# A change to a kernel

A Trainium2 kernel in Tile. Each change is traced through the code before it is run; then its result is given, and at the end why.

## The inputs

From the reference program:

~~~python
D_MODEL = 1024
BATCH = 1
SEQ = 1024
DEPTH = 1
D_MIX = D_MODEL
D_A = D_MIX // 2
D_B = D_MIX - D_A
N_HEADS_A = 4
HEAD_DIM_A = D_A // N_HEADS_A
CHUNK = 128
N_GROUPS_B = 4
GROUP_DIM_B = D_B // N_GROUPS_B
D_IN = 3 * D_A + 2 * D_B
EPS = 1e-6
kernel_name = "hybrid_gmlp_fnet_encoder_layer"
_first_inputs = setup_inputs
_narrow_inputs = setup_inputs
_drawn_inputs = setup_inputs
def setup_inputs(seed: int = 0) -> dict:
    key = jax.random.key(seed)
    ks = jax.random.split(key, 16)
    f32 = jnp.float32
    x = jax.random.normal(ks[0], (BATCH, SEQ, D_MODEL), f32)
    pre_g = 1.0 + 0.02 * jax.random.normal(ks[1], (DEPTH, D_MODEL), f32)
    post_g = 1.0 + 0.02 * jax.random.normal(ks[2], (DEPTH, D_MODEL), f32)
    w_in = jax.random.normal(ks[3], (DEPTH, D_MODEL, D_IN), f32) * D_MODEL ** -0.5
    ln_g = 1.0 + 0.02 * jax.random.normal(ks[4], (DEPTH, D_A), f32)
    ln_b = 0.02 * jax.random.normal(ks[5], (DEPTH, D_A), f32)
    w_s = jax.random.normal(ks[6], (DEPTH, N_HEADS_A, CHUNK, CHUNK), f32) * CHUNK ** -0.5
    b_s = 0.02 * jax.random.normal(ks[7], (DEPTH, N_HEADS_A, CHUNK), f32)
    w_f = jax.random.normal(ks[8], (DEPTH, N_GROUPS_B, GROUP_DIM_B, GROUP_DIM_B), f32) * GROUP_DIM_B ** -0.5
    b_f = 0.02 * jax.random.normal(ks[9], (DEPTH, N_GROUPS_B, GROUP_DIM_B), f32)
    w_out = jax.random.normal(ks[10], (DEPTH, D_MIX, D_MODEL), f32) * D_MIX ** -0.5
    return {"x": x, "pre_g": pre_g, "post_g": post_g, "w_in": w_in,
            "ln_g": ln_g, "ln_b": ln_b, "w_s": w_s, "b_s": b_s,
            "w_f": w_f, "b_f": b_f, "w_out": w_out}
def setup_inputs(seed=0):
    import zlib
    import numpy as np
    out = dict(_first_inputs(seed))
    spreads = {}
    factors = {}
    for name, (base, spread) in spreads.items():
        noise = np.random.default_rng([zlib.crc32(name.encode()), seed]).standard_normal(out[name].shape)
        drawn = base * np.exp(spread * noise) if base else spread * noise
        out[name] = __import__('jax').numpy.asarray(drawn.astype(out[name].dtype))
    for name, factor in factors.items():
        out[name] = (out[name] * factor).astype(out[name].dtype)
    return out
def setup_inputs(seed=0):
    out = dict(_narrow_inputs(seed))
    wider = {'post_g': 4.42, 'ln_g': 7.21, 'ln_b': 6.11, 'b_s': 6.78, 'b_f': 4.28}
    for name, times in wider.items():
        mean = out[name].mean()
        out[name] = (mean + times * (out[name] - mean)).astype(out[name].dtype)
    return out
def setup_inputs(seed=0):
    import zlib
    import numpy as np
    out = dict(_drawn_inputs(seed))
    spreads = {}
    factors = {}
    for name, (base, spread) in spreads.items():
        noise = np.random.default_rng([zlib.crc32(name.encode()), seed]).standard_normal(out[name].shape)
        drawn = base * np.exp(spread * noise) if base else spread * noise
        out[name] = __import__('jax').numpy.asarray(drawn.astype(out[name].dtype))
    for name, factor in factors.items():
        out[name] = (out[name] * factor).astype(out[name].dtype)
    return out
~~~

## The kernel

This version passes the check below.

~~~python
from contextlib import ExitStack
import concourse.bass as bass
import concourse.tile as tile
from concourse import mybir
from concourse.masks import make_identity
from concourse._compat import with_exitstack
F32 = mybir.dt.float32
F32R = mybir.dt.float32r
AF = mybir.ActivationFunctionType
ALU = mybir.AluOpType
PE = mybir.EngineType.PE
P = 128
S = 1024
D = 1024
KT = D // P
EPS = 1e-6
WARM = 8
LOAD_HALF = 1
FOLD_AT = (0, 1, 3, 4, 5, 7, 8, 10)
WZ_AT = (2, 6)
GATE_AT = (2, 4, 6, 8)
Z_AT = (3, 5, 6, 7, 9, 10, 12, 13)
DFT_AT = (14, 15, 16, 17)
FOURIER_AT = (16, 17, 18, 20)
RSQRT2 = 0.7071067811865476
@with_exitstack
def encoder_layer_kernel(
    ctx: ExitStack,
    tc: tile.TileContext,
    x0: bass.AP,
    xT: bass.AP,
    x: bass.AP,
    w_nat: bass.AP,
    w_fea: bass.AP,
    w_out: bass.AP,
    w_sT: bass.AP,
    w_f: bass.AP,
    b_s: bass.AP,
    post_g: bass.AP,
    dft: bass.AP,
    out: bass.AP,
):
    nc = tc.nc
    big = ctx.enter_context(tc.tile_pool(name="big", bufs=1))
    con = ctx.enter_context(tc.tile_pool(name="con", bufs=1))
    sm = ctx.enter_context(tc.tile_pool(name="sm", bufs=4))
    ps = ctx.enter_context(tc.tile_pool(name="ps", bufs=8, space=bass.MemoryType.PSUM))
    NS = 40
    def slot(name, shape=(P, 1024), dt=F32):
        return big.tile(list(shape), dt, tag="S", name=name, bufs=NS)
    tmp = raw_slot = slot
    def quad(name, shape, dt=F32):
        return big.tile(list(shape), dt, tag="Q", name=name, bufs=2)
    def bank(name):
        return ps.tile([P, 512], F32, tag="ps", name=name)
    def split(src, hi, lo, hi_on_act=True):
        if hi_on_act:
            nc.scalar.copy(hi, src)
        else:
            nc.vector.tensor_copy(hi, src)
        nc.vector.tensor_tensor(lo, src, hi.bitcast(F32), op=ALU.subtract)
    def mm3(o, lh, ll, rh, rl, start, stop, **kw):
        nc.tensor.matmul(o, lh, rh, start=start, stop=False, **kw)
        nc.tensor.matmul(o, lh, rl, start=False, stop=False, **kw)
        nc.tensor.matmul(o, ll, rh, start=False, stop=stop, **kw)
    head = slot("head")
    wv0 = raw_slot("wv0")
    head0 = con.tile([P, 276], F32, name="head0")
    vec_sb = head0[:, 0:20]
    nc.sync.dma_start(head0, x0[:, 0:276])
    nc.sync.dma_start(wv0[:, 0:512], w_nat[1, 0])
    nc.sync.dma_start(head[:, 256:1024], x0[:, 276:1044])
    pre_g, ln_g, b_f, ln_b = (vec_sb[:, a:b] for a, b in ((0, 8), (8, 12), (12, 16), (16, 20)))
    ones = con.tile([P, P], F32, name="ones")
    nc.vector.memset(ones, 1.0)
    ones_r = con.tile([P, P], F32R, name="ones_r")
    nc.scalar.copy(ones_r, ones)
    expo = con.tile([P, 8], F32, name="expo")
    nc.gpsimd.memset(expo, -0.5)
    eps = con.tile([P, 1], F32, name="eps")
    nc.gpsimd.memset(eps, EPS)
    ident = con.tile([P, P], F32, name="ident")
    make_identity(nc, ident)
    def rsqrt(dst, src):
        nc.gpsimd.tensor_tensor(dst, src, expo[:, 0:src.shape[1]], op=ALU.pow)
    pe_order = tc.manual_schedule(engines={PE})
    ctx.enter_context(pe_order)
    warm = bank("warm")
    for i in range(WARM):
        nc.tensor.matmul(warm[:, 0:P], ones, ones, start=True, stop=True)
    halves = [slice(0, 512), slice(512, 1024)]
    hh, hl, wv = [], [], []
    sq = tmp("sq")
    xs = {}
    def square(kt):
        if kt == 0:
            nc.scalar.activation(sq[:, 0:256], head0[:, 20:276], AF.Square)
            nc.scalar.activation(sq[:, 256:1024], head[:, 256:1024], AF.Square)
        else:
            sq1 = tmp(f"sq{kt}")
            nc.scalar.activation(sq1, xs[kt], AF.Square)
            nc.vector.tensor_tensor(sq, sq, sq1, op=ALU.add)
    wvh = quad("wvh", (P, 8, 512), F32R)
    for kt in range(KT):
        if kt == 0:
            xr, pg = head, pre_g[:, 0:1]
        else:
            xr = raw_slot(f"xr{kt}")
            nc.sync.dma_start(xr, xT[kt - 1])
            pg = pre_g[:, kt:kt + 1]
        if kt % 2 == 0:
            wr = wv0 if kt == 0 else raw_slot(f"wv{kt}")
            wv.append((wvh[:, kt:kt + 2], slot(f"wvl{kt}", (P, 2, 512), F32R)))
        wrv = wr.rearrange("p (k n) -> p k n", k=2)[:, kt % 2]
        wh, wl = (t[:, kt % 2] for t in wv[-1])
        if kt > 0:
            nc.sync.dma_start(wrv, w_nat[1, kt])
        h = slot(f"hh{kt}", dt=F32R)
        l = slot(f"hl{kt}", dt=F32R)
        hh.append(h)
        hl.append(l)
        if kt == 0:
            split(wrv, wh, wl, hi_on_act=False)
        for sl in ([slice(0, 256), slice(256, 640), slice(640, 1024)] if kt == 0 else [slice(0, 1024)]):
            src = head0[:, 20:276] if kt == 0 and sl.start == 0 else xr[:, sl]
            nc.scalar.activation(h[:, sl], src, AF.Copy, scale=pg)
            nc.vector.scalar_tensor_tensor(l[:, sl], src, pg, h[:, sl].bitcast(F32), op0=ALU.mult, op1=ALU.subtract)
        if kt > 0:
            split(wrv, wh, wl)
        if kt > 0:
            square(kt - 1)
        xs[kt] = xr
    square(KT - 1)
    sqh = tmp("sqh", dt=F32R)
    sql = tmp("sql", dt=F32R)
    split(sq, sqh, sql)
    def chunk(t, c):
        return t[:, c * P:(c + 1) * P]
    def row_sum(o, hi, lo, sl):
        nc.tensor.matmul(o, ones_r, hi[:, sl], start=True, stop=False)
        nc.tensor.matmul(o, ones_r, lo[:, sl], start=False, stop=True)
    rcol = con.tile([P, 8], F32, name="rcol")
    msq = con.tile([P, 8], F32, name="msq")
    R = slot("R")
    Rq = [sm.tile([P, 512], F32, tag="t", name=f"Rq{i}", bufs=4) for i in range(2)]
    def stat_rows(i):
        prow = bank(f"prow{i}")
        row_sum(prow, sqh, sql, halves[i])
        nc.scalar.copy(Rq[i], prow)
    def diagonal(o, t, scale):
        nc.vector.scalar_tensor_tensor(sm.tile([P, P], F32, name="junk", bufs=1), t, scale, ident, op0=ALU.mult, op1=ALU.mult, accum_out=o)
    def stat_finish():
        for i in range(8):
            diagonal(msq[:, i:i + 1], chunk(Rq[i // 4], i % 4), 1.0 / D)
        nc.vector.tensor_scalar_add(msq, msq, EPS)
        rsqrt(rcol, msq)
    def rstd_row():
        for i, sl in enumerate(halves):
            r = R[:, sl]
            nc.scalar.activation(r, Rq[i], AF.Abs_reciprocal_sqrt, bias=eps, scale=1.0 / D)
            t = sm.tile([P, 512], F32, tag="t", name=f"newton{i}", bufs=4)
            nc.vector.tensor_tensor(t, r, r, op=ALU.mult)
            nc.vector.scalar_tensor_tensor(t, Rq[i], D * EPS, t, op0=ALU.add, op1=ALU.mult)
            nc.vector.tensor_scalar(t, t, -0.5 / D, 1.5, op0=ALU.mult, op1=ALU.add)
            nc.vector.tensor_tensor(r, r, t, op=ALU.mult)
    v = quad("v", (P, 8, 512))
    def v_finish(c, pv):
        vt = v[:, c]
        nc.scalar.activation(vt, pv, AF.Gelu, scale=rcol[:, c:c + 1])
        st = sm.tile([P, 6], F32, name="st")
        nc.vector.bn_stats(st, vt)
        mv = sm.tile([P, 2], F32, name="mv")
        nc.vector.bn_aggr(mv, st)
        ve = sm.tile([P, 1], F32, name="ve")
        nc.vector.tensor_scalar_add(ve, mv[:, 1:2], EPS)
        rs = sm.tile([P, 1], F32, name="rs")
        rsqrt(rs, ve)
        nb = sm.tile([P, 1], F32, name="nb")
        nc.vector.scalar_tensor_tensor(nb, mv[:, 0:1], -1.0, rs, op0=ALU.mult, op1=ALU.mult)
        nc.scalar.activation(vt, vt, AF.Identity, scale=rs, bias=nb)
    def v_step(pv, c, kt):
        wh, wl = (t[:, kt % 2] for t in wv[kt // 2])
        mm3(pv, chunk(hh[kt], c), chunk(hl[kt], c), wh, wl, kt == 0, kt == KT - 1)
    wz = []
    acc = con.tile([P, 260], F32, name="acc")
    h512 = con.tile([P, KT], F32, name="h512")
    def wz_load(i):
        wr = raw_slot(f"wz{i}")
        wrv = wr.rearrange("p (k n) -> p k n", k=2)
        nc.sync.dma_start(wrv, w_nat[0, 2 * i:2 * i + 2].rearrange("k p n -> p k n"))
        fw = tmp(f"fw{i}", (P, 2, 512))
        w4 = wrv.rearrange("p k (g c) -> p k g c", g=4)
        e4 = fw[:, :, 0:260].rearrange("p k (g c) -> p k g c", g=4)
        o4 = fw[:, :, 260:512].rearrange("p k (g c) -> p k g c", g=4)
        a, b = w4[:, :, :, 1:64], w4[:, :, :, 127:64:-1]
        nc.vector.tensor_tensor(e4[:, :, :, 1:64], a, b, op=ALU.add)
        nc.vector.tensor_tensor(o4, a, b, op=ALU.subtract)
        nc.vector.tensor_copy(e4[:, :, :, 0:65:64], w4[:, :, :, 0:65:64])
        for k in range(2):
            kt = 2 * i + k
            h5 = h512[:, kt:kt + 1]
            nc.vector.tensor_tensor(h5, hh[kt].bitcast(F32)[:, 512:513], hl[kt].bitcast(F32)[:, 512:513], op=ALU.add)
            if kt == 0:
                nc.vector.tensor_scalar_mul(acc, fw[:, k, 0:260], h5)
            else:
                nc.vector.scalar_tensor_tensor(acc, fw[:, k, 0:260], h5, acc, op0=ALU.mult, op1=ALU.add)
        t = slot(f"wzh{i}", (P, 2, 512), F32R), slot(f"wzl{i}", (P, 2, 512), F32R)
        split(fw, *t)
        wz.append(t)
    wsTb = slot("wsTb", (P, 2, 512))
    ws_sb, Tb = wsTb[:, 0], wsTb[:, 1]
    wfcs = slot("wfcs")
    wf_sb, cs_sb = wfcs[:, 0:512], wfcs[:, 512:641]
    def const_load():
        nc.sync.dma_start(ws_sb, w_sT)
        nc.sync.dma_start(Tb, b_s.broadcast_to([P, 512]))
        nc.sync.dma_start(cs_sb, dft[:, 780:909])
        nc.sync.dma_start(wf_sb, w_f)
    def feature_load(f):
        wr = raw_slot(f"wf{f}r")
        nc.sync.dma_start(wr, w_fea[f])
        wh = slot(f"wf{f}h", dt=F32R)
        wl = slot(f"wf{f}l", dt=F32R)
        split(wr, wh, wl)
        return wh, wl
    pvs = [bank(f"pv{c}") for c in range(7)]
    for cs in (range(2), range(2, 5), range(5, 7)):
        for term in range(3):
            for c in cs:
                nc.tensor.matmul(pvs[c], chunk((hl if term == 2 else hh)[0], c), wv[0][term == 1][:, 0], start=term == 0, stop=False)
    for kt in range(1, KT):
        for c in range(7):
            v_step(pvs[c], c, kt)
            if kt == KT - 1:
                v_finish(c, pvs[c])
            if (kt, c) in ((5, 6), (6, 2)):
                stat_rows(kt - 5)
        if kt == 6:
            stat_finish()
            rstd_row()
            wq = [feature_load(0)]
            wz_load(0)
            const_load()
            wq.append(feature_load(1))
            wz_load(1)
    pv = bank("pv7")
    for kt in range(KT):
        v_step(pv, 7, kt)
    v_finish(7, pv)
    pz = []
    folds = {}
    def z_fold(kt):
        hs = tmp(f"hs{kt}")
        nc.sync.dma_start(hs, xT[kt - 1] if kt else x0[:, 20:1044])
        nc.vector.scalar_tensor_tensor(hs, hs, pre_g[:, kt:kt + 1], R, op0=ALU.mult, op1=ALU.mult)
        sd = tmp(f"sd{kt}", (P, 2, 4, P))
        hv = hs.rearrange("p (b a) -> p a b", a=8)
        for i, op in enumerate((ALU.add, ALU.subtract)):
            nc.vector.tensor_tensor(sd[:, i, 1:4], hv[:, 1:4], hv[:, 7:4:-1, ::-1], op=op)
            nc.vector.tensor_tensor(sd[:, i, 0, 1:P], hs[:, 4:512:4], hs[:, 1020:512:-4], op=op)
            nc.vector.tensor_copy(sd[:, i, 0, 0:1], hs[:, 0:1])
        folds[kt] = tmp(f"fh{kt}", (P, 2, 4, P), F32R), tmp(f"fl{kt}", (P, 2, 4, P), F32R)
        split(sd, *folds[kt])
    def z_step(kt):
        if kt == 0:
            pz.extend(bank(f"pz{t}") for t in range(4))
        fh, fl = folds[kt]
        wh, wl = (t[:, kt % 2] for t in wz[kt // 2])
        for t in range(4):
            for i, cs in enumerate((slice(0, 260), slice(260, 512))):
                for j, (l, r) in enumerate(((fh, wh), (fh, wl), (fl, wh))):
                    nc.tensor.matmul(pz[t][:, cs], l[:, i, t], r[:, cs], start=kt == 0 and i == 0 and j == 0, stop=kt == KT - 1 and i == 1 and j == 2, skip_group_check=True)
    z = []
    def z_evac():
        nc.vector.tensor_scalar_mul(acc, acc, R[:, 512:513])
        zu = slot("zu", (P, 2, 4, P), F32R)
        zr = [slot(f"zr{i}", (P, 2, 4, P)) for i in range(2)]
        z.extend([zu, zr[0][:, 0], zr[0][:, 1], zr[1][:, 0]])
        for t in range(4):
            for cs, c0, c1 in ((slice(0, 260), 0, 65), (slice(260, 512), 65, P)):
                pv = pz[t][:, cs].rearrange("p (g c) -> p g c", g=4)
                if t == 0:
                    split(pv, zu[:, 0, :, c0:c1], zu[:, 1, :, c0:c1])
                else:
                    nc.scalar.copy(z[t][:, :, c0:c1], pv)
    Z = []
    def dft_group(g):
        H = tmp(f"H{g}", (P, 10, 65))
        T = tmp(f"T{g}", (P, 10, 65))
        Zm = tmp(f"Zm{g}", (P, 8, 65))
        pa, pb = bank(f"pa{g}"), bank(f"pb{g}")
        def mm(o, lhsT, c0, c1, first, last):
            nc.tensor.matmul(o, lhsT, dft_sb[:, c0:c1], start=first, stop=last, skip_group_check=True)
        zu = z[0]
        mm3(pa[:, 0:260], zu[:, 0, g], zu[:, 1, g], du[:, 0], du[:, 1], True, False, skip_group_check=True)
        mm(pa[0:65, 0:260].rearrange("p (m r k) -> p m r k", m=2, r=2)[:, :, 0], acc[:, g * 65:g * 65 + 65], 650, 780, False, False)
        mm(pa[:, 260:390], z[2][:, g], 390, 520, False, True)
        mm(pb[:, 0:130], z[1][:, g], 260, 390, True, False)
        mm(pb[:, 130:260], z[3][:, g], 520, 650, False, True)
        nc.scalar.copy(H[:, 0:6], pa[:, 0:390].rearrange("p (a k) -> p a k", a=6))
        nc.scalar.copy(H[:, 6:10], pb[:, 0:260].rearrange("p (a k) -> p a k", a=4))
        def tt(o, a, b, op):
            nc.vector.tensor_tensor(o, a, b, op=op)
        def stt(o, n, c, e):
            nc.vector.scalar_tensor_tensor(o, n, c, e, op0=ALU.mult, op1=ALU.add)
        tt(T[:, 0:2], H[:, 6:8], H[:, 8:10], ALU.add)
        tt(T[:, 2:4], H[:, 6:8], H[:, 8:10], ALU.subtract)
        h, t, q = H[64:P], T[64:P], Zm[64:P]
        tt(t[:, 4:6], h[:, 1:4:2], h[:, 5:3:-1], ALU.add)
        tt(t[:, 6:8], h[:, 1:4:2], h[:, 5:3:-1], ALU.subtract)
        tt(t[:, 8], t[:, 3], t[:, 0], ALU.add)
        tt(t[:, 9], t[:, 3], t[:, 0], ALU.subtract)
        tt(q[:, 0:7:6], t[:, 4:8:2], t[:, 1:3], ALU.add)
        tt(q[:, 4:1:-2], t[:, 4:8:2], t[:, 1:3], ALU.subtract)
        stt(q[:, 7:0:-6], t[:, 8:10], RSQRT2, t[:, 5:8:2])
        stt(q[:, 3:6:2], t[:, 8:10], -RSQRT2, t[:, 5:8:2])
        h, t, q = H[0:65], T[0:65], Zm[0:65]
        tt(t[:, 4:6], h[:, 0:3:2], h[:, 4:6], ALU.add)
        tt(t[:, 6:8], h[:, 0:3:2], h[:, 4:6], ALU.subtract)
        tt(t[:, 8], t[:, 1], t[:, 2], ALU.add)
        tt(t[:, 9], t[:, 1], t[:, 2], ALU.subtract)
        tt(q[:, 0:3:2], t[:, 4:8:2], t[:, 0:4:3], ALU.add)
        tt(q[:, 4:7:2], t[:, 4:8:2], t[:, 0:4:3], ALU.subtract)
        stt(q[:, 1:4:2], t[:, 8:10], RSQRT2, t[:, 5:8:2])
        stt(q[:, 5:8:2], t[:, 8:10], -RSQRT2, t[:, 5:8:2])
        zs = slot(f"Z{g}", (P, 2, 8, 65), F32R)
        split(Zm, zs[:, 0], zs[:, 1])
        Z.append(zs)
    cw = {}
    def channel_split():
        wfs = slot("wfs", (P, 2, 512), F32R)
        css = slot("css", (P, 2, P), F32R)
        split(wf_sb, wfs[:, 0], wfs[:, 1])
        split(cs_sb[:, 0:P], css[:, 0], css[:, 1])
        split(dft_sb[:, 0:260], du[:, 0], du[:, 1])
        cw["w"], cw["c"] = wfs, css
    def channel_dft():
        ch = slot("cwh", (P, 2, 512), F32R)
        cl = slot("cwl", (P, 2, 512), F32R)
        pc = bank("pc")
        mm3(pc, cw["c"][:, 0], cw["c"][:, 1], cw["w"][:, 0], cw["w"][:, 1], True, True)
        split(pc, ch[:, 0], cl[:, 0])
        for t in (ch, cl):
            nc.vector.tensor_scalar_mul(t[:, 1], t[:, 0].bitcast(F32), cs_sb[:, 128:129])
        cw["m"] = ch, cl
    def gate_bias():
        pt = bank("pt")
        row_sum(pt, wss[:, 0], wss[:, 1], slice(0, 512))
        for hd in range(4):
            sl = slice(hd * P, (hd + 1) * P)
            nc.vector.scalar_tensor_tensor(Tb[:, sl], pt[:, sl], ln_b[:, hd:hd + 1], Tb[:, sl], op0=ALU.mult, op1=ALU.add)
    wss = slot("wss", (P, 2, 512), F32R)
    split(ws_sb, wss[:, 0], wss[:, 1])
    def feature_tile(f, epilogue):
        wh, wl = wq[f]
        for half, sl in enumerate(halves):
            pf = bank(f"pf{f}{half}")
            for kt in range(KT):
                ks = slice(kt * P, (kt + 1) * P)
                mm3(pf, wh[:, ks], wl[:, ks], hh[kt][:, sl], hl[kt][:, sl], kt == 0, kt == KT - 1)
            if 2 * f + half in FOURIER_AT:
                fourier_group(FOURIER_AT.index(2 * f + half))
            epilogue(half, sl, pf)
            if half == LOAD_HALF and f + 2 < 12:
                wq.append(feature_load(f + 2))
            after(2 * f + half)
    Bf = []
    def fourier_group(g):
        if g == 0:
            Bf.append(quad("mixB", (P, 4, S)))
        Bg = Bf[0][:, g].rearrange("p (k n) -> p k n", k=8)
        gs = slice(g * P, (g + 1) * P)
        ch, cl = cw["m"]
        for half in range(2):
            ks = slice(half * 4, half * 4 + 4)
            po = [bank(f"po{g}{half}{i}") for i in range(2)]
            for i in range(2):
                mm3(po[i][:, 0:260], ch[:, i, gs], cl[:, i, gs], Z[g][:, 0, ks], Z[g][:, 1, ks], True, True)
            p0, p1 = (p[:, 0:260].rearrange("p (k n) -> p k n", k=4) for p in po)
            nc.scalar.activation(Bg[:, ks, 0:65], p0, AF.Identity, bias=b_f[:, g:g + 1])
            lo = 4 - half * 4
            rev = Bg[:, lo:lo + 4, 127:64:-1][:, ::-1, :]
            nc.vector.tensor_scalar_add(rev, p1[:, :, 1:64], b_f[:, g:g + 1])
    U = quad("mixA", (P, 4, S))
    def gate_head(hd):
        hs = slice(hd * P, (hd + 1) * P)
        tb = Tb[:, hs].unsqueeze(1).broadcast_to([P, 4, P])
        for half, sl in enumerate(halves):
            pg = bank(f"pg{hd}{half}")
            for i in range(4):
                c = half * 4 + i
                nc.tensor.matmul(pg[:, i * P:(i + 1) * P], v[:, c, hs], ws_sb[:, hs], start=i == 0, stop=i == 3, skip_group_check=True)
            t = sm.tile([P, 512], F32, tag="t", name="gate", bufs=4)
            nc.vector.scalar_tensor_tensor(t.rearrange("p (c n) -> p c n", c=4), pg.rearrange("p (c n) -> p c n", c=4), ln_g[:, hd:hd + 1], tb, op0=ALU.mult, op1=ALU.add)
            nc.vector.tensor_tensor(U[:, hd, sl], U[:, hd, sl], t, op=ALU.mult)
    def u_epilogue(f):
        def run(half, sl, pf):
            t = sm.tile([P, 512], F32, tag="t", name="t", bufs=4)
            nc.vector.tensor_tensor(t, pf, R[:, sl], op=ALU.mult)
            nc.scalar.activation(U[:, f, sl], t, AF.Gelu)
        return run
    def g_epilogue(src):
        def run(half, sl, pf):
            t = sm.tile([P, 512], F32, tag="t", name="t", bufs=4)
            nc.vector.tensor_tensor(t, pf, R[:, sl], op=ALU.mult)
            nc.scalar.activation(t, t, AF.Silu)
            m = src()[:, sl]
            nc.vector.tensor_tensor(m, t, m, op=ALU.mult)
        return run
    gate_at = GATE_AT
    z_at = Z_AT
    dft_sb = slot("dft_sb", (P, 780))
    du = slot("du", (P, 2, 260), F32R)
    def after(i):
        if i == gate_at[0]:
            gate_bias()
        for kt in range(KT):
            if FOLD_AT[kt] == i:
                z_fold(kt)
        for j in range(2):
            if WZ_AT[j] == i:
                wz_load(2 + j)
        if i in gate_at:
            gate_head(gate_at.index(i))
        if i in z_at:
            kt = z_at.index(i)
            z_step(kt)
        if i == 9:
            nc.sync.dma_start(dft_sb, dft[:, 0:780])
            channel_split()
        if i == z_at[-1]:
            channel_dft()
            z_evac()
        if i in DFT_AT:
            dft_group(DFT_AT.index(i))
    for f in range(4):
        feature_tile(f, u_epilogue(f))
    for f in range(4, 8):
        feature_tile(f, g_epilogue(lambda f=f: U[:, f - 4]))
    W = {}
    def quarter(q, i):
        r, c = {"11": (0, 0), "12": (0, 1), "21": (1, 0), "22": (1, 1)}[q]
        k = 4 * r + 2 * i
        return w_out[k:k + 2, :, c * 512:(c + 1) * 512].rearrange("k p n -> p k n")
    def w_split(key, i, src):
        h = slot(f"wo{key}{i}h", (P, 2, 512), F32R)
        l = slot(f"wo{key}{i}l", (P, 2, 512), F32R)
        split(src, h, l)
        W[key, i] = h, l
    raw = {}
    def w_high(key):
        for i in range(2):
            W[key, i] = slot(f"wo{key}{i}h", (P, 2, 512), F32R), slot(f"wo{key}{i}l", (P, 2, 512), F32R)
            nc.scalar.copy(W[key, i][0], raw[key, i])
    def w_low(key, i):
        h, l = W[key, i]
        nc.vector.tensor_tensor(l, raw[key, i], h.bitcast(F32), op=ALU.subtract)
    def w_raw(key, i):
        raw[key, i] = slot(f"wo{key}{i}", (P, 2, 512))
        nc.sync.dma_start(raw[key, i], quarter(key, i))
    def w_load(key, i):
        w_raw(key, i)
        w_split(key, i, raw[key, i])
    def w_sum(key, i, base, add):
        t = raw.pop((base, i))
        if (add, i) in raw:
            nc.vector.tensor_tensor(t, t, raw[add, i], op=ALU.add)
        else:
            nc.gpsimd.dma_start(t, quarter(add, i), accum_op=ALU.add)
        raw[key, i] = t
    mixB = lambda: Bf[0]
    def block(m, c):
        return m[:, :, c * P:(c + 1) * P]
    def comb_tile(name):
        return slot(name, (P, 2, 4, P), F32R)
    def plain_ops(c):
        out = []
        for n, m in (("a", U), ("b", mixB())):
            t = comb_tile(f"pl{n}{c}")
            split(block(m, c), t[:, 0], t[:, 1])
            out.append(t)
        return out
    sums_of = {}
    def operand(g, key):
        A11, A12, A21, A22 = (block(m, 2 * g + j) for j in range(2) for m in (U, mixB()))
        first = {"q1": A11, "p2": A12, "q4": A22}
        parts = {"q5": ("s1", A21, A22), "q6": ("s2", A11, "s1"), "q7": ("s3", A21, A11), "q3": ("s4", A12, "s2")}
        t = comb_tile(f"c{key}{g}")
        if key in parts:
            n, l, r = parts[key]
            src = sums_of[g, n] = sm.tile([P, 4, P], F32, tag="t", name=n, bufs=4)
            nc.vector.tensor_tensor(src, l, sums_of[g, r] if isinstance(r, str) else r, op=ALU.subtract)
        else:
            src = first[key]
        if key == "q4":
            nc.scalar.activation(t[:, 0], src, AF.Copy, scale=-1.0)
            yield t
            nc.vector.scalar_tensor_tensor(t[:, 1], src, -1.0, t[:, 0].bitcast(F32), op0=ALU.mult, op1=ALU.subtract)
        else:
            nc.scalar.copy(t[:, 0], src)
            yield t
            nc.vector.tensor_tensor(t[:, 1], src, t[:, 0].bitcast(F32), op=ALU.subtract)
        yield
    FULL = ("q1", "q5", "q6", "p2", "q7", "q3", "q4")
    ORDER = [(g, k) for g in range(1, 4) for k in FULL]
    WITH = {"q1": "11", "q5": "T1", "q6": "T2", "p2": "21", "q7": "T3", "q3": "22", "q4": "T4"}
    def product(o, t, key, start, stop, lo=0, hi=512):
        for e in range(4):
            wh, wl = (w[:, e % 2, lo:hi] for w in W[key, e // 2])
            mm3(o, t[:, 0, e], t[:, 1, e], wh, wl, start and e == 0, stop and e == 3, skip_group_check=True)
    for f in range(8, 12):
        feature_tile(f, g_epilogue(lambda f=f: Bf[0][:, f - 8]))
        if f < 10:
            for key in ("11", "21"):
                w_load(key, f - 8)
                del raw[key, f - 8]
        elif f == 10:
            for key in ("12", "22"):
                for i in range(2):
                    w_raw(key, i)
            for i in range(2):
                w_split("12", i, raw["12", i])
    x_t = x.rearrange("(c p) d -> c p d", c=8)
    out_t = out.rearrange("(c p) d -> c p d", c=8)
    xin, yt, ssq, part = {}, {}, {}, {}
    pg_sb = slot("pg_sb")
    DIRECT = 1, 6, 7
    def x_load(c):
        if c not in DIRECT:
            return
        xin[c] = slot(f"x{c}")
        nc.sync.dma_start(xin[c], x_t[c])
    due = []
    ready = {}
    def y_part(c, n, src, lo, hi, outs=()):
        w = hi - lo
        j = len(ready.setdefault(c, []))
        ready[c].append((src, lo, hi))
        if j == 0:
            ssq[c] = sm.tile([P, 4], F32, name="ssq")
            part[c] = sm.tile([P, 1], F32, name="part")
        jk = sm.tile([P, 512], F32, tag="t", name="jk", bufs=4)
        nc.scalar.activation(jk[:, 0:w], src, AF.Square, accum_out=ssq[c][:, j:j + 1])
        nc.vector.tensor_scalar_add(part[c], ssq[c][:, j:j + 1], D * EPS if j == 0 else part[c])
        if j == n - 1:
            rs = sm.tile([P, 1], F32, name="rsy")
            rsqrt(rs, part[c])
            part[c] = rs
        if c in DIRECT:
            nc.vector.tensor_tensor(yt[c][:, lo:hi], src, pg_sb[:, lo:hi], op=ALU.mult)
        if j == n - 1:
            if outs:
                y_out(c, outs)
            else:
                due.append(c)
    def y_out(c, outs):
        if c not in DIRECT:
            for src, lo, hi in ready[c]:
                nc.vector.scalar_tensor_tensor(yt[c][:, lo:hi], src, part[c], pg_sb[:, lo:hi], op0=ALU.mult, op1=ALU.mult)
            nc.gpsimd.dma_start(yt[c], x_t[c], accum_op=ALU.add)
        for lo, hi in outs:
            if c in DIRECT:
                nc.vector.scalar_tensor_tensor(yt[c][:, lo:hi], yt[c][:, lo:hi], part[c], xin[c][:, lo:hi], op0=ALU.mult, op1=ALU.add)
            nc.sync.dma_start(out_t[c][:, lo:hi], yt[c][:, lo:hi])
    cuts = (0, 256), (256, 512)
    pl = [plain_ops(c) for c in range(2)]
    for i in range(2):
        w_split("22", i, raw["22", i])
    for i in range(2):
        w_raw("11", i)
    nc.sync.dma_start(pg_sb, post_g.broadcast_to([P, D]))
    nc.vector.tensor_scalar_mul(pg_sb, pg_sb, float(D) ** 0.5)
    sums = (("T1", "11", "12"), ("T2", "T1", "22"), ("T3", "12", "22"), ("T4", "T2", "21"))
    ops = {}
    def stream():
        old = None
        for g, key in ORDER:
            o = operand(g, key)
            if old:
                next(old)
            ops[g, key] = next(o)
            old = o
            yield
        next(old)
        pl[1] = plain_ops(1)
        yield
    def y_due(cs):
        for c in list(cs):
            if c in due:
                due.remove(c)
                y_out(c, [(0, D)])
    ahead = stream()
    def make_sum(j):
        for i in range(2):
            w_sum(sums[j][0], i, *sums[j][1:])
    def split_sum(j):
        for i in range(2):
            w_split(sums[j][0], i, raw[sums[j][0], i])
    ctx.enter_context(tc.manual_schedule(engines={mybir.EngineType.DVE}))
    pys = {}
    for k, (c, n) in enumerate(((0, 0), (0, 1), (1, 1))):
        if n == 0:
            yt[c] = slot(f"y{c}")
        py = pys[c, n] = bank(f"py{c}{n}")
        product(py, pl[c][0], "1" + str(n + 1), True, False)
        product(py, pl[c][1], "2" + str(n + 1), False, True)
        next(ahead)
        if k < 2:
            make_sum(k)
            split_sum(k)
        if k == 1:
            for i in range(2):
                raw.pop(("22", i))
            make_sum(2)
            make_sum(3)
        if c == 0:
            y_part(c, 2, py, n * 512, n * 512 + 512)
    lo, hi = slice(0, 512), slice(512, 1024)
    at = {}
    w_high("T3")
    LATE = {"q1": (2, 0), "q5": (2, 1), "q6": (3, 0), "p2": (3, 1)}
    for g, key in ORDER:
        a, b = 2 * g, 2 * g + 1
        op = ops.pop((g, key))
        before = due[:]
        if key == "q1":
            at[g] = [bank(f"b{n}{g}") for n in "abc"]
            yt[a], yt[b] = slot(f"y{a}"), slot(f"y{b}")
        ba, bb, bc = at[g]
        done = None
        if key == "q1":
            product(ba, op, "11", True, False)
            nc.scalar.copy(yt[b][:, lo], ba)
        elif key == "q5":
            product(bc, op, "T1", True, False)
            nc.vector.tensor_tensor(yt[b][:, hi], bc, yt[b][:, lo], op=ALU.subtract)
        elif key == "q6":
            product(bb, op, "T2", True, False)
            nc.vector.tensor_tensor(yt[a][:, hi], bb, yt[b][:, lo], op=ALU.subtract)
            x_load(b)
        elif key == "p2":
            product(ba, op, "21", False, True)
            done = a, ba, 0, 512
        elif key == "q7":
            product(bb, op, "T3", False, False)
            nc.vector.tensor_tensor(yt[b][:, hi], bb, yt[b][:, hi], op=ALU.add)
            done = b, yt[b][:, hi], 512, 1024
            x_load(a)
        elif key == "q3":
            product(bc, op, "22", False, True)
            nc.vector.tensor_tensor(yt[a][:, hi], bc, yt[a][:, hi], op=ALU.add)
            done = a, yt[a][:, hi], 512, 1024
        else:
            product(bb, op, "T4", False, True)
            nc.vector.tensor_tensor(yt[b][:, lo], yt[b][:, lo], bb, op=ALU.subtract)
            done = b, yt[b][:, lo], 0, 512
        next(ahead, None)
        if done:
            y_part(done[0], 2, *done[1:])
        if g > 1 or key in FULL[4:]:
            y_due(before)
        if g == 1 and key in LATE:
            j, i = LATE[key]
            w_low(sums[j][0], i)
            if key == "q5":
                w_high("T4")
        if (g, key) == (3, "q7"):
            x_load(1)
            yt[1] = slot("y1")
            y_part(1, 3, pys[1, 1], 512, 1024)
    y_due(due)
    for l, h in cuts:
        py = bank(f"py1{l}")[:, 0:256]
        product(py, pl[1][0], "11", True, False, l, h)
        product(py, pl[1][1], "21", False, True, l, h)
        y_part(1, 3, py, l, h, [(512, 1024), (0, 512)])
def _dft_consts():
    import numpy as np
    r, k2, c = np.arange(128), np.arange(65), np.arange(128)
    def cis(s):
        a = 2 * np.pi * ((s[:, None] * k2[None, :]) % 1024) / 1024
        return np.stack([np.cos(a), -np.sin(a)], axis=1)
    u = cis(4 * r)
    sign = np.where(r % 2 == 0, 1.0, -1.0)[:, None, None]
    m = [u, sign * u, cis(1 + 8 * r), cis(2 + 8 * r), cis(3 + 8 * r)]
    alt = np.broadcast_to(np.where(k2 % 2 == 0, 1.0, -1.0), (128, 2, 65))
    b = 2 * np.pi * ((c[:, None] * np.where(r <= 64, r, r - 64)[None, :]) % 128) / 128
    n = 1.0 / np.sqrt(1024.0 * 128.0)
    cs = n * np.where(r <= 64, np.cos(b), np.sin(b))
    parts = [t.reshape(128, 130) for t in m + [alt]] + [cs, np.where(r <= 64, 1.0, -1.0)[:, None]]
    return np.concatenate(parts, axis=1).astype(np.float32)
def kernel(**inputs):
    import numpy as np
    import concourse.bacc as _bacc
    from concourse.bass_utils import run_bass_kernel_spmd as _run
    a = {k: np.asarray(v) for k, v in inputs.items()}
    x = a["x"][0]
    w = a["w_in"][0]
    u, v, ga, z, gb = (w[:, i * 512:(i + 1) * 512] for i in range(5))
    fea = np.concatenate([u, ga, gb], axis=1).reshape(8, 128, 12, 128).transpose(2, 1, 0, 3).reshape(12, 128, 1024)
    arrays = {
        "x0": np.concatenate([a["pre_g"].reshape(8, 128).T, a["ln_g"].reshape(4, 128).T, a["b_f"].reshape(4, 128).T, a["ln_b"].reshape(4, 128).T, x.T[0:128]], axis=1),
        "xT": x.T[128:].reshape(7, 128, 1024),
        "x": x,
        "w_nat": np.stack([z.reshape(8, 128, 512), v.reshape(8, 128, 512)]),
        "w_fea": fea,
        "w_out": a["w_out"][0].reshape(8, 128, 1024),
        "w_sT": a["w_s"][0].transpose(2, 0, 1).reshape(128, 512),
        "w_f": a["w_f"][0].transpose(1, 0, 2).reshape(128, 512),
        "b_s": a["b_s"].reshape(1, 512),
        "post_g": a["post_g"].reshape(1, 1024),
        "dft": _dft_consts(),
    }
    arrays = {f"in_{k}": np.ascontiguousarray(v) for k, v in arrays.items()}
    nc = _bacc.Bacc("TRN2", target_bir_lowering=False, num_devices=1)
    args = {k[3:]: nc.dram_tensor(k, v.shape, mybir.dt.from_np(v.dtype), kind="ExternalInput").ap() for k, v in arrays.items()}
    args["out"] = nc.dram_tensor("out_0", (S, D), F32, kind="ExternalOutput").ap()
    with tile.TileContext(nc) as tc:
        encoder_layer_kernel(tc, **args)
    r = _run(nc, [arrays], core_ids=[0])
    return r.results[0]["out_0"].reshape(1, S, D)
~~~

## The check

Each version is built for the chip and then run in the instruction-level simulator with its race detector on. The run must end, and the outputs must be finite and agree with the reference within bounds. A version can fail by a data race, a semaphore race, a deadlock, NaN or inf, wrong values, a read of memory that it has not written, or a refusal by the build. The simulator fills memory that was never written with NaN and refuses most reads of bytes that still belong to an earlier tile. Tile gives a tile its slot at its first write; tiles of one tag take their slots in the order in which the code first writes them, while other ready work may be reordered; a deadlock over slots is found when the kernel is built.

## Change 1, to the kernel above

~~~diff
--- before.py
+++ after.py
@@ -473,13 +473,6 @@
         return m[:, :, c * P:(c + 1) * P]
     def comb_tile(name):
         return slot(name, (P, 2, 4, P), F32R)
-    def plain_ops(c):
-        out = []
-        for n, m in (("a", U), ("b", mixB())):
-            t = comb_tile(f"pl{n}{c}")
-            split(block(m, c), t[:, 0], t[:, 1])
-            out.append(t)
-        return out
     sums_of = {}
     def operand(g, key):
         A11, A12, A21, A22 = (block(m, 2 * g + j) for j in range(2) for m in (U, mixB()))
@@ -501,13 +494,29 @@
             yield t
             nc.vector.tensor_tensor(t[:, 1], src, t[:, 0].bitcast(F32), op=ALU.subtract)
         yield
-    FULL = ("q1", "q5", "q6", "p2", "q7", "q3", "q4")
-    ORDER = [(g, k) for g in range(1, 4) for k in FULL]
+    ORDER = [(g, k) for k in ("q1", "p2", "q3", "q5", "q6", "q7", "q4") for g in (0, 1)]
+    ORDER += [(2, "q1"), (3, "q1"), (2, "q5"), (3, "q5"), (2, "q6"), (3, "q6"), (2, "p2"), (2, "q7"), (3, "q7"), (2, "q4"), (3, "q4")]
+    ORDER += [(2, "q3"), (3, "q3"), (3, "p2")]
+    GEN = ORDER[:4] + [(g, k) for g in (0, 1) for k in ("q5", "q6", "q3")] + ORDER[10:]
+    CALLS = (2, 2, 2, 1, 0, 1, 0, 1, 1)
     WITH = {"q1": "11", "q5": "T1", "q6": "T2", "p2": "21", "q7": "T3", "q3": "22", "q4": "T4"}
     def product(o, t, key, start, stop, lo=0, hi=512):
         for e in range(4):
             wh, wl = (w[:, e % 2, lo:hi] for w in W[key, e // 2])
             mm3(o, t[:, 0, e], t[:, 1, e], wh, wl, start and e == 0, stop and e == 3, skip_group_check=True)
+    ops = {}
+    def stream():
+        old = None
+        for g, key in GEN:
+            o = operand(g, key)
+            if old:
+                next(old)
+            ops[g, key] = next(o)
+            old = o
+            yield
+        next(old)
+        yield
+    ahead = stream()
     for f in range(8, 12):
         feature_tile(f, g_epilogue(lambda f=f: Bf[0][:, f - 8]))
         if f < 10:
@@ -515,16 +524,19 @@
                 w_load(key, f - 8)
                 del raw[key, f - 8]
         elif f == 10:
-            for key in ("12", "22"):
+            for i in range(2):
+                w_load("22", i)
+            for key in ("11", "12"):
                 for i in range(2):
                     w_raw(key, i)
-            for i in range(2):
-                w_split("12", i, raw["12", i])
+        if f > 9:
+            next(ahead)
+    next(ahead)
     x_t = x.rearrange("(c p) d -> c p d", c=8)
     out_t = out.rearrange("(c p) d -> c p d", c=8)
     xin, yt, ssq, part = {}, {}, {}, {}
     pg_sb = slot("pg_sb")
-    DIRECT = 1, 6, 7
+    DIRECT = 4, 6, 7
     def x_load(c):
         if c not in DIRECT:
             return
@@ -562,118 +574,89 @@
             if c in DIRECT:
                 nc.vector.scalar_tensor_tensor(yt[c][:, lo:hi], yt[c][:, lo:hi], part[c], xin[c][:, lo:hi], op0=ALU.mult, op1=ALU.add)
             nc.sync.dma_start(out_t[c][:, lo:hi], yt[c][:, lo:hi])
-    cuts = (0, 256), (256, 512)
-    pl = [plain_ops(c) for c in range(2)]
-    for i in range(2):
-        w_split("22", i, raw["22", i])
-    for i in range(2):
-        w_raw("11", i)
     nc.sync.dma_start(pg_sb, post_g.broadcast_to([P, D]))
     nc.vector.tensor_scalar_mul(pg_sb, pg_sb, float(D) ** 0.5)
-    sums = (("T1", "11", "12"), ("T2", "T1", "22"), ("T3", "12", "22"), ("T4", "T2", "21"))
-    ops = {}
-    def stream():
-        old = None
-        for g, key in ORDER:
-            o = operand(g, key)
-            if old:
-                next(old)
-            ops[g, key] = next(o)
-            old = o
-            yield
-        next(old)
-        pl[1] = plain_ops(1)
-        yield
     def y_due(cs):
         for c in list(cs):
             if c in due:
                 due.remove(c)
                 y_out(c, [(0, D)])
-    ahead = stream()
-    def make_sum(j):
-        for i in range(2):
-            w_sum(sums[j][0], i, *sums[j][1:])
-    def split_sum(j):
-        for i in range(2):
-            w_split(sums[j][0], i, raw[sums[j][0], i])
+    lo, hi = slice(0, 512), slice(512, 1024)
+    cuts = (0, 256), (256, 512)
+    at = {}
     ctx.enter_context(tc.manual_schedule(engines={mybir.EngineType.DVE}))
-    pys = {}
-    for k, (c, n) in enumerate(((0, 0), (0, 1), (1, 1))):
-        if n == 0:
-            yt[c] = slot(f"y{c}")
-        py = pys[c, n] = bank(f"py{c}{n}")
-        product(py, pl[c][0], "1" + str(n + 1), True, False)
-        product(py, pl[c][1], "2" + str(n + 1), False, True)
-        next(ahead)
-        if k < 2:
-            make_sum(k)
-            split_sum(k)
-        if k == 1:
-            for i in range(2):
-                raw.pop(("22", i))
-            make_sum(2)
-            make_sum(3)
-        if c == 0:
-            y_part(c, 2, py, n * 512, n * 512 + 512)
-    lo, hi = slice(0, 512), slice(512, 1024)
-    at = {}
-    w_high("T3")
-    LATE = {"q1": (2, 0), "q5": (2, 1), "q6": (3, 0), "p2": (3, 1)}
-    for g, key in ORDER:
+    for n, (g, key) in enumerate(ORDER):
         a, b = 2 * g, 2 * g + 1
         op = ops.pop((g, key))
         before = due[:]
         if key == "q1":
-            at[g] = [bank(f"b{n}{g}") for n in "abc"]
+            at[g] = [bank(f"b{m}{g}") for m in ("abcd" if g == 3 else "abc")]
             yt[a], yt[b] = slot(f"y{a}"), slot(f"y{b}")
-        ba, bb, bc = at[g]
-        done = None
-        if key == "q1":
+        ba, bb, bc = at[g][:3]
+        halves3 = list(zip((ba, at[g][-1]), cuts))
+        done = []
+        if key == "q1" and g == 3:
+            for t, (l, h) in halves3:
+                product(t[:, 0:256], op, "11", True, False, l, h)
+                nc.scalar.copy(yt[b][:, l:h], t[:, 0:256])
+        elif key == "q1":
             product(ba, op, "11", True, False)
             nc.scalar.copy(yt[b][:, lo], ba)
+        elif key == "q3":
+            product(bc, op, "22", g < 2, g > 1)
+            if g < 2:
+                nc.vector.tensor_tensor(yt[b][:, hi], bc, yt[b][:, lo], op=ALU.add)
         elif key == "q5":
-            product(bc, op, "T1", True, False)
-            nc.vector.tensor_tensor(yt[b][:, hi], bc, yt[b][:, lo], op=ALU.subtract)
+            product(bc, op, "T1", g > 1, g < 2)
+            nc.vector.tensor_tensor(yt[b][:, hi], bc, yt[b][:, hi if g < 2 else lo], op=ALU.subtract)
         elif key == "q6":
             product(bb, op, "T2", True, False)
             nc.vector.tensor_tensor(yt[a][:, hi], bb, yt[b][:, lo], op=ALU.subtract)
             x_load(b)
-        elif key == "p2":
+        elif key == "p2" and g < 3:
             product(ba, op, "21", False, True)
-            done = a, ba, 0, 512
+            done.append((a, 2, ba, 0, 512))
         elif key == "q7":
             product(bb, op, "T3", False, False)
             nc.vector.tensor_tensor(yt[b][:, hi], bb, yt[b][:, hi], op=ALU.add)
-            done = b, yt[b][:, hi], 512, 1024
+            done.append((b, 2, yt[b][:, hi], 512, 1024))
             x_load(a)
-        elif key == "q3":
-            product(bc, op, "22", False, True)
-            nc.vector.tensor_tensor(yt[a][:, hi], bc, yt[a][:, hi], op=ALU.add)
-            done = a, yt[a][:, hi], 512, 1024
-        else:
+        elif key == "q4":
             product(bb, op, "T4", False, True)
             nc.vector.tensor_tensor(yt[b][:, lo], yt[b][:, lo], bb, op=ALU.subtract)
-            done = b, yt[b][:, lo], 0, 512
-        next(ahead, None)
-        if done:
-            y_part(done[0], 2, *done[1:])
-        if g > 1 or key in FULL[4:]:
-            y_due(before)
-        if g == 1 and key in LATE:
-            j, i = LATE[key]
-            w_low(sums[j][0], i)
-            if key == "q5":
+            done.append((b, 2, yt[b][:, lo], 0, 512))
+        if key == ("q6" if g < 2 else "q3"):
+            nc.vector.tensor_tensor(yt[a][:, hi], bc, yt[a][:, hi], op=ALU.add)
+            done.append((a, 3 if g == 3 else 2, yt[a][:, hi], 512, 1024))
+        for _ in range(CALLS[n] if n < len(CALLS) else 1):
+            next(ahead, None)
+        if n == 1:
+            for i in range(2):
+                w_sum("T1", i, "11", "12")
+                w_split("T1", i, raw["T1", i])
+        elif n == 3:
+            for i in range(2):
+                w_sum("T2", i, "T1", "22")
+                del raw["22", i]
+                w_sum("T3", i, "12", "22")
+            for i in range(2):
+                w_split("T2", i, raw["T2", i])
+                w_sum("T4", i, "T2", "21")
+        elif n == 5:
+            w_high("T3")
+        elif n in (6, 7):
+            w_low("T3", n - 6)
+            if n == 7:
                 w_high("T4")
-        if (g, key) == (3, "q7"):
-            x_load(1)
-            yt[1] = slot("y1")
-            y_part(1, 3, pys[1, 1], 512, 1024)
-    y_due(due)
-    for l, h in cuts:
-        py = bank(f"py1{l}")[:, 0:256]
-        product(py, pl[1][0], "11", True, False, l, h)
-        product(py, pl[1][1], "21", False, True, l, h)
-        y_part(1, 3, py, l, h, [(512, 1024), (0, 512)])
+        elif n in (8, 9):
+            w_low("T4", n - 8)
+        if key == "p2" and g == 3:
+            for t, (l, h) in halves3:
+                product(t[:, 0:256], op, "21", False, True, l, h)
+                y_part(a, 3, t[:, 0:256], l, h, [(512, 1024), (0, 512)])
+        for d in done:
+            y_part(*d)
+        y_due(before)
 def _dft_consts():
     import numpy as np
     r, k2, c = np.arange(128), np.arange(65), np.arange(128)
~~~

### Trace

1. Hunks in the diff's order.
   - `plain_ops` is removed. It made "S" tiles for blocks 0 and 1.
   - `ORDER` now covers groups 0 to 3. `GEN` and `CALLS` are new. `stream()` moves before the f loop and walks `GEN`, without the `pl[1]` part.
   - At f == 10, "22" is loaded and split, and "11" and "12" are loaded raw. `next(ahead)` runs for f = 10 and 11, and once after the loop.
   - `DIRECT` becomes 4, 6, 7.
   - The `pl`, `pys`, `make_sum` and `LATE` code goes.
   - The main loop has new bank use: `abc`, or `abcd` for g == 3. It also has new start/stop flags, new sum timings, and a split `p2` at the end.

2. Weight names, last write before first product.
   - "11" and "21" are split at f = 8, 9. "22" is split at f = 10.
   - T1 is added and split at the end of n = 1, and read at n = 6.
   - T2 is `w_sum("T2", i, "T1", "22")` at n = 3 while `raw["22", i]` still exists, so the Vector add runs; it is read at n = 8.
   - `del raw["22", i]` follows, so T3 = 12 + 22 takes the accumulating DMA. Its high part comes at n = 5 and its low parts at n = 6, 7; it is read at n = 10.
   - T4 gets "21" by DMA after the T2 split. High is at n = 7, low at n = 8, 9, read at n = 12.
   - Every weight precedes its product.

3. Algebra for g < 2.
   - `q3` opens bc with start=True, and yt[b][hi] = q3 + q1. `q5` adds, giving bc = q3 + q5, and yt[b][hi] = bc − (q3 + q1) = q5 − q1.
   - `q6` gives yt[a][hi] = q6 − q1, then adds bc: q3 + q5 + q6 − q1. This equals the old sum.
   - `q7` and `q4` are as before.
   - The read of bc between the two products is a read inside an open accumulation group. The PSUM page of the Trainium skill says hardware allows that when synchronised, and Tile orders the pair. Closed for the chip.

4. Banks, by first write.
   - ba0, ba1, bc0, bc1, bb0, bb1 make six. Group 2 adds three and group 3 four.
   - ba0 is last read by y_out of c = 0 at n = 9, and ba1 by that of c = 2 at n = 10. bc0 and bc1 end at n = 8 and 9, bb0 and bb1 at n = 12 and 13.
   - At n = 15, ba3 and bd3 join ba2, with the older six finished.
   - The last phase holds at most seven: ba2, ba3, bd3, bc2, bc3, bb2, bb3. No wait cycle.

5. Tag "t", four slots.
   - The longest holders are s2(2) and s2(3), kept until their `q3` operands are generated.
   - `next(old)` writes the old low part before the new source is made, so one s3 plus one `jk` makes four. Around `q6`, s1(3), s2(2), s2(3) and a `jk` are also four. Closed.

6. Tag "S", 40 slots.
   - After f = 11: 16 of hh/hl, the two wq tiles of f = 11, R, 12 weight tiles, 6 raw, 2 operands. That gives 39.
   - At n = 5: 12 + T1 4 + T2 4 + T3 4 + raw 4 + pg_sb 1 + yt 4 = 33, plus six operand tiles after the call at its end: 39.
   - Fits by count.

7. Do the early operands read finished data?
   - (0,q1) and (1,q1) read `U`, finished at f = 7. (0,p2) reads mixB and is generated after f = 11. Closed.

8. Is each operand complete when its product reads it?
   - In `operand`, the first `next` writes `t[:, 0]` and yields. The second writes `t[:, 1]`.
   - In `stream`, call j writes the high half of GEN[j−1] and, by `next(old)`, the low half of GEN[j−2]. A product on GEN index k therefore needs k + 2 calls before it, since `product` reads `t[:, 1, e]` through `mm3`'s `ll`.

9. Calls before each n. Three are made before the loop: f = 10, f = 11, and the one after. `CALLS = (2, 2, 2, 1, 0, 1, 0, 1, 1)` runs after the product of each trip.

   | n | operand | k | needed | made |
   |---|---|---|---|---|
   | 0 | (0,q1) | 0 | 2 | 3 |
   | 1 | (1,q1) | 1 | 3 | 5 |
   | 2 | (0,p2) | 2 | 4 | 7 |
   | 3 | (1,p2) | 3 | 5 | 9 |
   | 4 | (0,q3) | 6 | 8 | 10 |
   | 5 | (1,q3) | 9 | 11 | 10 |

   The last row falls short by one.

10. Recheck of that row.
    - `GEN` is four entries, then (0,q5), (0,q6), (0,q3), (1,q5), (1,q6), (1,q3) at indices 4 to 9, then `ORDER[10:]`. `ORDER[5]` is (1,q3).
    - Call 10, the single call after n = 3, makes `ops[1, "q3"]` with its scalar copy into `t[:, 0]`, plus the low half of (1,q6). CALLS[4] is 0.
    - At n = 5, `ops.pop` succeeds and `product(bc, op, "22", ...)` is traced, while the subtract into `t[:, 1]` is traced only by call 11, at the end of n = 5.
    - Could Tile's ordering repair it? It tracks dependencies in the order traced, so the later write becomes a write after read. It does not feed the matmul.
    - `t` has its slot from the write of `t[:, 0]`. The bytes of `t[:, 1]` are those of an earlier "S" tile, or unwritten under this tile.

11. Remaining trips. n = 6 is k 4 with 11 calls, n = 7 is k 7 with 11, n = 8 is k 5 with 12, n = 9 is k 8 with 13. From n = 10, n + 4 calls cover n + 2. At n = 27 the generator is exhausted and `next(ahead, None)` is harmless. Only (1,q3) falls short.

12. Weighing. Banks, "t" slots, "S" slots, weight names and the algebra all hold, so the build is expected to finish. The read of the low half of operand (1,q3) at n = 5, before its only write, happens on every schedule. The simulator should refuse it as a read of bytes not written by this tile, before any output can be compared.

Verdict before the run: it reads memory that it has not written, or goes out of bounds (chance of passing: 3 in 100).

### Result

The version read memory that it had not written, or went out of bounds.

~~~text
RuntimeError: Attempt to read data for sbuf tensor cq31_2170 (id: 307) accessed memory that's potentially conflicting with
  - hh6_178 (line 50, id: 45)
~~~

## Trying a fix

Steps 8 to 10 found it: tensor cq31_2170 (id 307) is the (1,q3) operand, read at n = 5 before call 11 writes its low half, so those bytes still belong to hh6_178 (id 45, line 50). Call 11 must precede that product.

~~~diff
--- before.py
+++ after.py
@@ -499,5 +499,5 @@
     ORDER += [(2, "q3"), (3, "q3"), (3, "p2")]
     GEN = ORDER[:4] + [(g, k) for g in (0, 1) for k in ("q5", "q6", "q3")] + ORDER[10:]
-    CALLS = (2, 2, 2, 1, 0, 1, 0, 1, 1)
+    CALLS = (2, 2, 2, 1, 1, 0, 0, 1, 1)
     WITH = {"q1": "11", "q5": "T1", "q6": "T2", "p2": "21", "q7": "T3", "q3": "22", "q4": "T4"}
     def product(o, t, key, start, stop, lo=0, hi=512):
~~~

Call 11 now follows n = 4, so (1,q3) is complete before n = 5, and every later total of calls is unchanged. After n = 4 tag "S" holds 12 + 4 + 4 weights, 4 raw, pg_sb, 4 yt and 6 operands: 35 of 40. With T3's high part, n = 5 ends at 38. The order of "t" sources stays. The remaining risk is a wrong value or a race that the refused read had hidden. Chance of passing: 90 in 100.

The patched version passed the check.

The run confirms that call 11 at the end of n = 4 completes (1,"q3"); the patched version was not run on a chip. The patch cures the fault and gives up only a later start for (0,"q7"). Making that call after n = 3 would also meet the count. In the forecast, "4 yt" should be 2, so "35 of 40" is 33. With two T3 high tiles and five operands, "38" is 34.

## Why change 1 failed

The deciding rule comes from the code: `GEN` index k needs k + 2 calls before its product. Before the change `stream` walked `ORDER`, the order of the products. Three calls came before the first of them and one in each trip, so trip n had n + 3 calls for the n + 2 it needed.

A chip would be harmed too (not run): Tile orders accesses as traced, so the later subtract only becomes a write after the read, and the matmuls would take bytes that are not the low part of (1,"q3").

The trace in hindsight. The forecast was right, and steps 8 to 10 decided it. Step 10's alternative, "those of an earlier "S" tile, or unwritten", is settled by the message for the earlier tile.

Step 6 is false in "T3 4" at n = 5. `w_high` writes only the two high tiles then, and the low tiles are first written by `w_low` at n = 6 and 7. It is also false in "yt 4": `yt[1]` and `yt[3]` are written by the copies of `q1`, but `yt[0]` and `yt[2]` are first written by `q6` at n = 8 and 9. The sum is 29 rather than 33.

Its "six operand tiles" is false as well: call 11 leaves five, `GEN` indices 4, 5, 7, 8 and 10, so the total is 34 rather than 39. The conclusion that it fits stands.

The patched version settles, for its own call counts, that banks, "t" slots and "S" slots suffice. The trace named no second fault, and the run showed none.

To carry over. When a generator writes an operand in two stages and its production order differs from its consumption order, count for each product the calls made before it against its index in the production order plus the stage lag. A successful `ops.pop` shows only that the first stage ran.
